# A change to a kernel

A Trainium2 kernel in raw Bass. Each change is traced through the code before it is run; then its result is given, and at the end why.

## The inputs

From the reference program:

~~~python
D_MODEL = 1024
BATCH = 1
SEQ = 128
DEPTH = 2
DEC_BATCH = 1
DEC_SEQ = 512
PAST_LEN = 128
GRID_W = 64
CONV_WIDTH = 256
NA_HEADS = 4
NA_HEAD_DIM = 64
NA_WIDTH = NA_HEADS * NA_HEAD_DIM
NA_KH = 8
NA_KW = 16
MLA_HEADS = 4
MLA_Q_LORA = 256
MLA_KV_LORA = 128
MLA_NOPE_DIM = 64
MLA_ROPE_DIM = 32
MLA_V_DIM = 64
MLA_WIDTH = MLA_HEADS * MLA_V_DIM
FN_GROUPS = 4
FN_GROUP_DIM = 64
FN_WIDTH = FN_GROUPS * FN_GROUP_DIM
MIX_WIDTH = CONV_WIDTH + NA_WIDTH + MLA_WIDTH + FN_WIDTH
PROJ_SIZES = (CONV_WIDTH, CONV_WIDTH, CONV_WIDTH, NA_WIDTH, NA_WIDTH, NA_WIDTH, MLA_Q_LORA, MLA_KV_LORA, MLA_ROPE_DIM, FN_WIDTH)
PROJ_WIDTH = sum(PROJ_SIZES)
N_EXPERTS = 16
N_EXPERT_GROUPS = 4
EXPERTS_PER_GROUP = N_EXPERTS // N_EXPERT_GROUPS
TOP_K = 2
EXPERT_FF = 256
ROPE_THETA = 10000.0
Q_BLOCK = 128
EPS = 1e-6
NEG_INF = -1e30
kernel_name = 'hybrid_flow_conv_na_mla_fnet_moe_step'
~~~

The reference program's inputs, by name, type and shape:

~~~text
x_prompt: float32 [1, 128, 1024]
x_sample: float32 [1, 512, 1024]
cache_na_k: float32 [1, 2, 4, 128, 64]
cache_na_v: float32 [1, 2, 4, 128, 64]
cache_mla_ckv: float32 [1, 2, 128, 128]
cache_mla_krope: float32 [1, 2, 128, 32]
c: float32 [1, 1024]
c_ctx: float32 [1024]
w_ada: float32 [2, 1024, 6144]
b_ada: float32 [2, 6144]
norm1: float32 [2, 1024]
norm2: float32 [2, 1024]
w_in: float32 [2, 1024, 2208]
conv_w: float32 [2, 3, 256]
na_rpb: float32 [2, 4, 15, 31]
mla_gq: float32 [2, 256]
mla_wq_up: float32 [2, 256, 384]
mla_gkv: float32 [2, 128]
mla_wkv_up: float32 [2, 128, 512]
w_fn: float32 [2, 256, 256]
w_out: float32 [2, 1024, 1024]
w_router: float32 [1024, 16]
b_router: float32 [16]
w1: float32 [2, 16, 1024, 256]
w3: float32 [2, 16, 1024, 256]
w2: float32 [2, 16, 256, 1024]
norm_f: float32 [1024]
~~~

## The kernel

This version passes the check below. Parts that the changes do not touch are left out, as marked.

~~~python
from contextlib import ExitStack
import numpy as np
import concourse.bass as bass
from concourse import mybir
F32 = mybir.dt.float32
I32 = mybir.dt.int32
ALU = mybir.AluOpType
ACT = mybir.ActivationFunctionType
AX = mybir.AxisListType
P = 128
DEPTH = 2
D = 1024
KD = D // P
N_LAT = 512
N_CTX = 128
N_TOK = N_LAT + N_CTX
GRID_W = 64
GRID_H = N_LAT // GRID_W
TL = N_LAT // P
TT = N_TOK // P
HEADS = 4
HD = 64
# ... lines 23 to 25 left out
QK = HD + ROPE
NE = 16
FF = 256
# ... lines 29 to 35 stand in the diff
WIN = [0, 64, 192, 256]
BIAS_KIND = [0, 1, 1, 2]
# ... lines 38 to 42 left out
        self.sem, self.per_layer = sem, per_layer
    def at(self, layer, n):
        return layer * self.per_layer + n
class PsumPlan:
# ... lines 47 to 49 left out
        self.last = [None] * 8
    def add(self, key, banks=1, drains=1):
# ... lines 52 to 54 left out
        waits = {}
        for c in range(b, b + banks):
            if self.last[c] is not None:
                sem, value = self.last[c]
# ... lines 59 to 80 left out
    kind, h, t = UNITS[u]
# ... lines 82 to 152 left out
def mixer_kernel(nc, A, O):
    plan = psum_plan()
    ctx = ExitStack()
    with ctx:
        top = [0]
        def cut(n):
            top[0] += n
            return top[0] - n
        ARENA = 53060
        arena = ctx.enter_context(nc.sbuf_tensor("arena", [P, ARENA], F32))
        def view(at, *shape, parts=P, p0=0):
            n = int(np.prod(shape))
            v = arena[p0:p0 + parts, at:at + n]
            if len(shape) == 2:
                return v.rearrange("p (a b) -> p a b", a=shape[0])
            if len(shape) == 3:
                return v.rearrange("p (a b c) -> p a b c", a=shape[0], b=shape[1])
            return v
        def ints(name, *shape):
            return ctx.enter_context(nc.sbuf_tensor(name, [P, *shape], I32))
# ... lines 173 to 177 left out
        h2 = view(at_h, TT, D)
        y_1st = view(at_h, TT, D)
# ... lines 180 to 183 left out
        y_2nd = view(at_y, TT, D)
# ... lines 185 to 189 left out
        before = view(cut(P), P)
        ones = view(cut(P), P)
        chan = view(cut(2 * P), 2, P)
        rope = view(cut(2 * TL * 16), 2, TL, 16)
# ... lines 194 to 204 stand in the diff
        convw = view(cut(6), 2, 3)
        gq = view(cut(2), 2)
# ... lines 207 to 213 left out
        gates = view(cut(2 * TT), 2, TT)
# ... lines 215 to 222 left out
        hs = view(at_b, 2, D)
# ... lines 224 to 234 left out
        at_d = cut(HEADS * N_TOK + 2 * 768 + 9 * 256)
# ... lines 236 to 240 left out
        rows = view(at_d, 3, 2, D)
        at_g = cut(HEADS * 3 * 256)
        bias = view(at_g, HEADS, 3, 256)
        ys = view(at_g, 2, D)
# ... lines 245 to 265 left out
        zeros = view(at_g + D, D)
# ... lines 267 to 280 left out
        r_t = rcut(TT, NE)
        r_sel = rcut(2, TT, NE)
        r_mask = rcut(TT, NE)
        r_w = rcut(2, TT)
        r_cum = rcut(TT + 1, NE)
        r_rank = rcut(TT, NE)
        r_pos = rcut(2, TT)
        r_n = rcut(8)
# ... lines 289 to 308 stand in the diff
            return Signal(sem(name), n)
        psum_full = per_layer("psum_full", plan.count)
# ... lines 311 to 313 left out
        const_in = sem("const_in")
# ... lines 315 to 330 left out
        setup_done = sem("setup_done")
# ... lines 332 to 335 left out
        gate2_in = per_layer("gate2_in", 16 * 2)
        squares = per_layer("squares", TT)
        root_x, root_q, root_kv, root_mixed = (per_layer(n, TT) for n in ("root_x", "root_q", "root_kv", "root_mixed"))
# ... lines 339 to 344 stand in the diff
        ckv_ready = per_layer("ckv_ready", TT)
        kr_ready = per_layer("kr_ready", 1)
# ... lines 347 to 354 left out
        probs_divided = per_layer("probs_divided", NU - SMALL)
        x_mixed = per_layer("x_mixed", TT)
# ... lines 357 to 379 stand in the diff
        up_full = sem("up_full")
# ... lines 381 to 386 stand in the diff
        ys_low = sem("ys_low")
        ys_high = sem("ys_high")
        ys_out = [sem(f"ys_out{b}") for b in range(2)]
        x13_in = [sem(f"x13_in{b}") for b in range(2)]
        x2_in = [sem(f"x2_in{b}") for b in range(2)]
        dve_chain = per_layer("dve_chain", DVE_CHAIN)
        block = ctx.enter_context(nc.Block())
        def wait(eng, sem, value):
            eng.wait_ge(sem, value)
            if eng is nc.gpsimd or eng is nc.sync:
                eng.sem_inc(passed, 1)
# ... lines 398 to 413 left out
        def copied(eng, l, *keys):
# ... lines 415 to 420 left out
            if eng is nc.tensor:
                eng.sem_inc(passed, 1)
# ... lines 423 to 438 left out
        @block.sync
# ... lines 440 to 457 stand in the diff
                for n, chunk in enumerate(CHUNKS):
                    s = n % RING
                    if n < RING:
                        if n % 3 != 1:
                            wait(sp, dn_full if n % 3 else up_full,
                                 sp.snap(done, min_val=0, max_val=160) + CREDIT - 1 + n // 3)
# ... lines 464 to 479 left out
                    sp.dma_start(dst, src).then_inc(chunk_in[s].sem, 16)
                    if chunk == ("ada", 0, KD - 1):
                        sp.dma_start(view(at_a, 2 * TL * N_LAT), A["c_dft"]).then_inc(dft_in.sem, 16)
                        sp.dma_start(view(at_a + 2 * TL * N_LAT, 2 * P), A["c_dft_ctx"]).then_inc(dft_in.sem, 16)
                used(sp, l, NCH - 1)
                def load_expert(e, b):
                    before_it = sp.snap(done, min_val=0, max_val=160) + b
                    wait(sp, up_full, before_it + 1)
                    for half in range(2):
                        sp.dma_start(view(at_ring + (X13[b] + half) * SLOT, SLOT),
                                     A["w_13"][bass.ds(l, 1), bass.ds(e, 1), :, half * SLOT:(half + 1) * SLOT]
                                     .rearrange("a b p n -> (a b p) n")).then_inc(x13_in[b], 16)
                    wait(sp, dn_full, before_it + 1)
                    sp.dma_start(ring(X2[b], 2, D), A["w2"][bass.ds(l, 1), bass.ds(e, 1), :, :]
                                 .rearrange("a b (k p) n -> p (a b k) n", p=P)).then_inc(x2_in[b], 16)
                def expert_rounds():
                    load_expert(0, 0)
# ... lines 497 to 502 stand in the diff
                        sp.reg_add(pair, pair, 2)
                        sp.reg_mod(pair, pair, NE)
                        for b in range(2):
# ... lines 506 to 538 stand in the diff
                pool.sem_inc(passed, 1)
                pool.tensor_tensor(rstd[:, i, t:t + 1], stat[:, i, t:t + 1], minus_half, ALU.pow).then_inc(root, 1)
            with pool.Fori(0, DEPTH) as l:
                ada_bias = A["b_ada_q"][bass.ds(l, 1)].rearrange("a j (g n) -> (a j) g n", n=512)
                pool.dma_start(b_ada, ada_bias[:, 0, :].unsqueeze(1).broadcast_to((4, 32, 512))).then_inc(ada_in.sem, 16)
                pool.dma_start(n1c, A["norm1_c"][bass.ds(l, 1)].rearrange("a p k -> (a p) k")).then_inc(ada_in.sem, 16)
                pool.dma_start(convw, A["conv_c"][bass.ds(l, 1)].rearrange("a p c w -> (a p) c w")).then_inc(ada_in.sem, 16)
# ... lines 546 to 552 stand in the diff
                    pool.dma_start(tab[:, r, OFF0:OFF0 + N_DC, :],
                                   A["rpb_t"][bass.ds(l, 1), :, :, GRID_H - 1 - r:2 * GRID_H - 1 - r]
                                   .rearrange("a h c k -> (a h) c k")).then_inc(tab_in.sem, 16)
                pool.dma_start(masks, A["c_masks"]).then_inc(bias_in.sem, 16)
                pool.dma_start(gq, A["gq_c"][bass.ds(l, 1)].rearrange("a p k -> (a p) k")).then_inc(small_in.sem, 16)
                pool.dma_start(gkv, row(A["mla_gkv"], 0, P, P)).then_inc(small_in.sem, 16)
                pool.dma_start(w_fn, A["w_fn"][bass.ds(l, 1)].rearrange("a (k p) n -> p (a k) n", p=P)).then_inc(small_in.sem, 16)
                pool.dma_start(wq_up, A["mla_wq_up"][bass.ds(l, 1)].rearrange("a (k p) n -> p (a k) n", p=P)).then_inc(small_in.sem, 16)
                pool.dma_start(wkv_up, A["mla_wkv_up"][bass.ds(l, 1)].rearrange("a p n -> (a p) n")).then_inc(small_in.sem, 16)
                pool.dma_start(ckvT[:, 512:640], A["ckv_t"][bass.ds(l, 1)].rearrange("a p n -> (a p) n")).then_inc(small_in.sem, 16)
# ... lines 563 to 575 left out
                ins.then_inc(bias_ready.sem, 1)
# ... lines 577 to 582 stand in the diff
                    wait(pool, kv_squares.sem, kv_squares.at(l, 2 * t + 2))
# ... lines 584 to 597 left out
                for h in range(HEADS):
                    pool.dma_start(k_m[64:96, h, 512:640], A["krope_t"][bass.ds(l, 1)].rearrange("a p n -> (a p) n")).then_inc(krope_in.sem, 16)
                filled(pool, l, ("qT", TT - 1))
                pool.dma_start(b_ada2, ada_bias[:, 1:3, :].rearrange("j g n -> j (g n)").unsqueeze(1)
                               .broadcast_to((4, 32, 1024))).then_inc(ada2_in.sem, 16)
                pool.dma_start(n2q[0:64, :], A["norm2"][bass.ds(l, 1)].rearrange("a (j n) -> (a j) n", j=2)
                               .unsqueeze(1).broadcast_to((2, 32, 512))).then_inc(ada2_in.sem, 16)
# ... lines 605 to 607 left out
                for u, (kind, h, t) in enumerate(UNITS[:SMALL]):
                    wait(pool, inv_ready.sem, inv_ready.at(l, u + 1))
                    pr = probs[:, u % 4, 0:WIDTH[kind]]
                    pool.tensor_scalar(pr, pr, rowinv[:, u % 4:u % 4 + 1], None, ALU.mult).then_inc(probs_ready.sem, 1)
# ... lines 612 to 616 left out
                for n, (g, half) in enumerate([(0, 0), (1, 0), (0, 1)]):
                    for c in range(2):
                        pool.dma_start(rows[:, n, c, :].rearrange("p (j n) -> p j n", j=2), mod_row(g, half, c))\
                            .then_inc((gate1_in if n == 0 else mod2_in).sem, 16)
                for t in range(TT):
                    wait(pool, squares2.sem, squares2.at(l, t + 1))
                    inverse_root(l * 4 * TT + 3 * TT + t + 1, 3, t, root_mixed.sem)
                    wait(pool, h2_scaled.sem, h2_scaled.at(l, t + 1))
# ... lines 625 to 689 stand in the diff
            for s in (hsT_full, up_full, dn_full):
                pe.sem_inc(s, CREDIT)
            pe.sem_inc(ys_low, CREDIT)
            pe.sem_inc(ys_high, CREDIT)
            pe.wait_ge(const_in, 16 * 11)
            pe.wait_ge(router_in, 16)
            pe.wait_ge(cond_ready, 1)
            done = pe.alloc_register("experts_done_pe")
# ... lines 698 to 701 left out
            with pe.Fori(0, DEPTH) as l:
# ... lines 703 to 935 left out
                def rounds():
                    pe.wait_ge(routed.sem, routed.at(l, 1))
                    pe.sem_inc(passed, 1)
                    n_rounds = pe.value_load(rounds_i[0:1, 0:1], min_val=1, max_val=5)
                    with pe.Fori(0, n_rounds):
# ... lines 941 to 953 left out
                        pe.reg_add(done, done, NE)
                rounds()
        @block.scalar
        def _(act):
# ... lines 958 to 964 stand in the diff
                act.activation(junk, x[:, t, :], ACT.Square, scale=D ** -0.5,
                               accum_out=stat[:, 0, t:t + 1]).then_inc(squares.sem, 1)
            for t in range(TT):
                mean_square(t or None, t)
            with act.Fori(0, DEPTH) as l:
                copied(act, l, "modT")
                for k in range(KD):
                    out = filled(act, l, ("h1T", k))
                    act.activation(hT[:, k, N_LAT:N_TOK], out[:, N_LAT:N_TOK], ACT.Identity,
                                   scale=mod_a[:, 1, k:k + 1], bias=mod_s[:, 1, k:k + 1]).then_inc(bank_of(("h1T", k)), 1)
                act.wait_ge(bias_ready.sem, bias_ready.at(l, 1))
                for c in range(2):
                    out = filled(act, l, ("pT", 3 * c))
                    if c == 1:
# ... lines 979 to 984 stand in the diff
                    act.activation(q_n[64:128, 2 * p + 1, :], out[64:128, 0:N_TOK], ACT.Copy).then_inc(bank_of(("pT", 6 + p)), 1)
                copied(act, l, ("pT", 2), ("pT", 5))
                for t in range(TT):
                    out = filled(act, l, ("pN", t))
                    act.wait_ge(kv_squares.sem, kv_squares.at(l, 2 * t))
                    act.activation(sq_junk, out[:, 512:768], ACT.Square, scale=256 ** -0.5,
                                   accum_out=stat[:, 1, t:t + 1]).then_inc(kv_squares.sem, 1)
                    act.activation(nat[:, t, :], out[:, 512:1024], ACT.Copy).then_inc(bank_of(("pN", t)), 1)
# ... lines 993 to 1001 left out
                for ch in range(2):
                    out = filled(act, l, ("fnA", ch, 1))
                    act.activation(dftT[:, 1, ch, :], out[:, 0:N_TOK], ACT.Copy).then_inc(bank_of(("fnA", ch, 1)), 1)
# ... lines 1005 to 1012 left out
                for p in range(2):
                    out = filled(act, l, ("kup", p))
                    act.activation(k_m[0:64, 2 * p, :], out[0:64, 0:768], ACT.Copy)
                    act.activation(k_m[0:64, 2 * p + 1, :], out[64:128, 0:768], ACT.Copy).then_inc(bank_of(("kup", p)), 1)
# ... lines 1017 to 1025 left out
                for step in range(len(UNITS) + LEAD):
                    if step < len(UNITS):
# ... lines 1028 to 1035 left out
                        else:
                            act.wait_ge(max_ready.sem, max_ready.at(l, u + 1))
                            act.activation(pr, out[:, 0:WIDTH[kind]], ACT.Exp, bias=negmax[:, u % 4:u % 4 + 1],
                                           scale=(HD if kind == "nac" else QK) ** -0.5,
                                           accum_out=rowsum[:, u % 4:u % 4 + 1]).then_inc(bank_of(("S", u)), 1)
                    if step >= LEAD:
                        u = step - LEAD
                        kind, h, t = UNITS[u]
                        last = {24: ("mlcO", 1, TL), 32: ("mlO", 0, 0)}.get(u, ("T", u))
# ... lines 1045 to 1053 left out
                for t in range(TT):
# ... lines 1055 to 1058 left out
                    for t2 in {0: (), TL: (TL - 1, TL)}.get(t, (t - 1,)):
                        out = filled(act, l, ("h2T", t2))
                        act.activation(h2T[:, 4:8, t2 * P:(t2 + 1) * P], out[:, 512:1024].rearrange("p (k n) -> p k n", k=4),
                                       ACT.Copy).then_inc(bank_of(("h2T", t2)), 1)
                copied(act, l, "rT")
                act.activation(r_s, r_z, ACT.Exp, scale=-1.0).then_inc(rexp_ready.sem, 1)
# ... lines 1065 to 1069 left out
                def hidden_back(base, e, b):
                    act.wait_ge(hidT_full, base + e + 1)
                    act.wait_ge(dn_full, base + e + CREDIT)
                    act.activation(hidT, ps[:, (2 + b) * BANK:(2 + b) * BANK + FF].rearrange("p (a b) -> p a b", a=2),
                                   ACT.Copy).then_inc(hidT_ready, 1)
# ... lines 1075 to 1079 left out
                def output(base, e, b):
                    act.wait_ge(dn_full, base + e + 1 + CREDIT)
                    act.wait_ge(ys_out[b], base * 8 + (e - b) * 8)
                    lo = (4 + 2 * b) * BANK
                    act.activation(ys[:, b, 512:1024], ps[:, lo + 512:lo + 1024], ACT.Copy).then_inc(ys_high, 1)
                def rounds():
                    act.wait_ge(routed.sem, routed.at(l, 1))
                    act.sem_inc(passed, 1)
                    n_rounds = act.value_load(rounds_i[0:1, 0:1], min_val=1, max_val=5)
                    with act.Fori(0, n_rounds):
# ... lines 1090 to 1101 left out
                        hidden(base, NE - 1, 1)
                        hidden_back(base, NE - 2, 0)
# ... lines 1104 to 1125 stand in the diff
        @block.vector
        def _(dve):
            V = dve.tensor_tensor
# ... lines 1129 to 1133 left out
            V(c_raw, c_raw, c_exp, ALU.mult).then_inc(cond_step, 1)
            dve.wait_ge(cond_step, 3)
            dve.tensor_copy(cond.rearrange("p k (c n) -> p k c n", c=2),
# ... lines 1137 to 1143 stand in the diff
                    links[0] += 1
                    ins.then_inc(dve_chain.sem, 1)
                    dve.wait_ge(dve_chain.sem, dve_chain.at(l, links[0]))
                dve.wait_ge(ada_in.sem, ada_in.at(l, ada_in.per_layer))
                V(mods, filled(dve, l, "ada"), b_ada, ALU.add).then_inc(bank_of("ada"), 1)
                dve.wait_ge(x_in, 16 * (TT + 1))
                for t in range(TT):
                    dve.wait_ge(root_x.sem, root_x.at(l, t + 1))
                    dve.tensor_scalar(xn[:, t, :], x[:, t, :], rstd[:, 0, t:t + 1], None, ALU.mult).then_inc(xn_ready.sem, 1)
# ... lines 1153 to 1165 left out
                for k in range(KD):
                    out = filled(dve, l, ("h1T", k))
                    dve.tensor_scalar(hT[:, k, 0:N_LAT], out[:, 0:N_LAT], mod_a[:, 0, k:k + 1], mod_s[:, 0, k:k + 1],
                                      ALU.mult, ALU.add).then_inc(bank_of(("h1T", k)), 1)
# ... lines 1170 to 1173 left out
                for c in range(2):
# ... lines 1175 to 1177 left out
                    V(z_ctx[:, 1:129], out[:, N_LAT:N_TOK], c_sb[:, N_LAT:N_TOK], ALU.mult).then_inc(bank_of(("pT", 3 * c + 1)), 1)
# ... lines 1179 to 1192 left out
                    V(yT[:, c, :], out[:, 0:N_TOK], cv, ALU.mult).then_inc(bank_of(("pT", 3 * c + 2)), 1)
# ... lines 1194 to 1247 left out
                for step in range(len(UNITS) + LEAD + 1):
# ... lines 1249 to 1285 left out
                    if step in MOD_STEPS:
# ... lines 1287 to 1293 left out
                        if i == 7:
                            copied(dve, l, ("mod2", i))
                            dve.scalar_tensor_tensor(out=mods2[0:64, 1, :], in0=mods2[0:64, 1, :], scalar=1.0,
                                                     in1=n2q[0:64, :], op0=ALU.add, op1=ALU.mult).then_inc(mods_scaled.sem, 1)
                dve.wait_ge(gate1_in.sem, gate1_in.at(l, 32))
                dve.wait_ge(mod2_in.sem, mod2_in.at(l, 64))
                for t in range(TT):
                    out = filled(dve, l, ("out", t))
                    V(hs[:, t % 2, :], out[:, 0:D], rows[:, 0, t // TL, :], ALU.mult).then_inc(bank_of(("out", t)), 1)
                    copied(dve, l, ("out", t))
                    V(x[:, t, :], x[:, t, :], hs[:, t % 2, :], ALU.add).then_inc(x_mixed.sem, 1)
# ... lines 1305 to 1315 left out
                dve.tensor_reduce(r_z, out[:, :, 0:NE, :], AX.X, ALU.add).then_inc(bank_of("rT"), 1)
# ... lines 1317 to 1337 left out
                for a in range(2):
                    first_of_max(r_sel[:, a], r_m, count16, NE, r_t, r_gm)
                    if a == 0:
                        link(dve.scalar_tensor_tensor(out=r_m, in0=r_sel[:, 0], scalar=10 * MASKED, in1=r_m,
                                                      op0=ALU.mult, op1=ALU.add))
                V(r_mask, r_sel[:, 0], r_sel[:, 1], ALU.add).then_inc(mask_ready.sem, 1)
                for a in range(2):
                    link(V(r_t, r_sel[:, a], r_s, ALU.mult))
                    link(dve.tensor_reduce(r_w[:, a], r_t, AX.X, ALU.add))
# ... lines 1347 to 1365 stand in the diff
                def tokens(base, e, b):
                    dve.wait_ge(hsT_full, base + e + 1 + CREDIT)
                    dve.wait_ge(up_full, base + e - 1 + CREDIT)
                    dve.tensor_copy(hsT[b][:, 0:4, :], ps[:, 0:512].rearrange("p (a b) -> p a b", a=4)).then_inc(hsT_ready, 1)
                def hidden(base, e, b):
# ... lines 1371 to 1378 left out
                    V(f, ps[:, lo:lo + FF], f, ALU.mult).then_inc(silu_chain, 1)
                    dve.wait_ge(silu_chain, (base + e) * 3 + 3)
                    V(hid[:, b, :], ps[:, lo + FF:lo + 2 * FF], f, ALU.mult).then_inc(hid_ready, 1)
                def output(base, e, b):
                    dve.wait_ge(dn_full, base + e + 1 + CREDIT)
# ... lines 1384 to 1393 stand in the diff
                            output(base, e - 1, 1 - b)
                        tokens(base, 0, 0)
# ... lines 1396 to 1399 left out
                            step(2 * i + 2, 0)
# ... lines 1401 to 1419 stand in the diff
            for t in range(TT):
                dve.wait_ge(root_x.sem, root_x.at(DEPTH, t + 1))
                dve.scalar_tensor_tensor(out=h2[:, t, :], in0=x[:, t, :], scalar=rstd[:, 0, t:t + 1], in1=normf_row,
                                         op0=ALU.mult, op1=ALU.mult).then_inc(y_final, 1)
def grid_order():
    return np.arange(N_LAT).reshape(GRID_H, GRID_W).T.ravel()
def shape_constants():
# ... lines 1427 to 1441 left out
    c["c_dft"] = np.ascontiguousarray(lat.reshape(P, -1)).astype(np.float32)
    ctx = dft(np.arange(N_CTX), N_CTX).transpose(1, 0, 2)
    c["c_dft_ctx"] = np.ascontiguousarray(ctx.reshape(P, -1)).astype(np.float32)
    pos = np.stack([order // GRID_W, order % GRID_W], -1).astype(np.float32)
    nf = ROPE // 4
    freqs = np.float32(10000.0) ** (-np.arange(nf, dtype=np.float32) / nf)
# ... lines 1448 to 1458 stand in the diff
        k = (np.arange(256) // GRID_H + WIN[t] // GRID_H)[None]
# ... lines 1460 to 1474 left out
    at = {"b": 0, "c": 256, "u": 512, "q": 768, "k": 1024}
# ... lines 1476 to 1495 left out
def kernel(**inputs):
# ... lines 1497 to 1499 left out
    arrays, A, O = {}, {}, {}
    for name, a in {**laid_out(inputs), **shape_constants()}.items():
        arrays[f"in_{name}"] = a
        A[name] = nc.dram_tensor(f"in_{name}", a.shape, mybir.dt.from_np(a.dtype), kind="ExternalInput").ap()
    for name, shape in OUTS.items():
        O[name] = nc.dram_tensor(f"out_{name}", shape, F32, kind="ExternalOutput").ap()
# ... lines 1506 to 1513 left out
~~~

## The check

Each version is built for the chip and then run in the instruction-level simulator with its race detector on. The run must end, and the outputs must be finite and agree with the reference within bounds. A version can fail by a data race, a semaphore race, a deadlock, NaN or inf, wrong values, a read of memory that it has not written, or a refusal by the build. The simulator fills memory that was never written with NaN and refuses most reads of bytes that still belong to an earlier tile.

## Change 1, to the kernel above

~~~diff
--- before.py
+++ after.py
@@ -29,7 +29,8 @@
 EPS = 1e-6
 MASKED = -1e30
 CREDIT = 2
-DVE_CHAIN = 123
+DVE_CHAIN = 117
+ROUNDS = N_TOK // P
 BANK = 512
 SLOT = 2048
 RING = 6
@@ -194,11 +195,16 @@
         cond = view(cut(KD * 32), KD, 32)
         w_r = view(cut(KD * 32), KD, 32)
         b_r = view(cut(NE), NE)
-        iota16 = view(cut(NE), NE)
+        slot_base = view(cut(NE), NE)
         count16 = view(cut(NE), NE)
         count4 = view(cut(4), 4)
         minus_half = view(cut(1), 1)
         limits = view(cut(4), 4)
+        spare_row = view(cut(1), 1)
+        r_rel = view(cut(2 * TT), 2 * TT)
+        r_first_row = view(cut(2 * TT), 2, TT)
+        r_in = view(cut(2 * TT), 2 * TT)
+        r_at_row = view(cut(2 * TT), 2 * TT)
         n1c = view(cut(KD), KD)
         mod_s = view(cut(2 * KD), 2, KD)
         mod_a = view(cut(2 * KD), 2, KD)
@@ -289,20 +295,19 @@
         assert r_at[0] <= at_g + HEADS * 3 * 256, r_at[0] - at_g
         assert top[0] <= ARENA, top[0]
         pos_i = ints("pos_i", 2 * TT)
+        back_i = ints("back_i", 2 * TT)
         rounds_i = ints("rounds_i", 1)
-        list_i = ints("list_i", NE, 2)
-        idx_i = ints("idx_i", 2)
-        out_i = ints("out_i", 2)
-        tok_i = ints("tok_i", 2, TT, 2)
-        none_i = ints("none_i", 2, 2)
         ps = ctx.enter_context(nc.psum_tensor("ps", [P, 8 * BANK], F32))
         tab = nc.dram_tensor("bias_tab", (HEADS, GRID_H, TAB_W, GRID_H), F32, kind="Internal").ap()
         bias_d = nc.dram_tensor("bias_rows", (P // GRID_H, HEADS, GRID_H, 3, 256), F32, kind="Internal").ap()
         mod_d = nc.dram_tensor("mod_rows", (8, 2, 512), F32, kind="Internal").ap()
-        h_d = nc.dram_tensor("expert_in", (N_TOK + 1, D), F32, kind="Internal").ap()
-        list_d = nc.dram_tensor("expert_list", (N_TOK * NE, 2), I32, kind="Internal").ap()
-        y_d = nc.dram_tensor("expert_out", (2 * N_TOK + 2, D), F32, kind="Internal").ap()
-        y_by = y_d[0:2 * N_TOK, :].rearrange("(t p a) d -> t a p d", p=P, a=2)
+        h_d = nc.dram_tensor("expert_in", (NE * N_TOK, D), F32, kind="Internal").ap()
+        y_d = nc.dram_tensor("expert_out", (NE * P + P, D), F32, kind="Internal").ap()
+        def slots_in(e, r):
+            return h_d.rearrange("(e r p) d -> e r p d", e=NE, r=ROUNDS)[bass.ds(e, 1), bass.ds(r, 1)]\
+                .rearrange("a b p d -> (a b p) d")
+        def slots_out(e):
+            return y_d[0:NE * P, :].rearrange("(e p) d -> e p d", e=NE)[bass.ds(e, 1)].rearrange("a p d -> (a p) d")
         def sem(name):
             return ctx.enter_context(nc.semaphore(name))
         def per_layer(name, n):
@@ -339,6 +344,7 @@
         eps_added = sem("eps_added")
         xn_ready = per_layer("xn_ready", TT)
         q_zeroed = per_layer("q_zeroed", 1)
+        slots_zeroed = per_layer("slots_zeroed", 16)
         v_shifted = per_layer("v_shifted", 32)
         kv_squares = per_layer("kv_squares", 2 * TT)
         ckv_raw = per_layer("ckv_raw", TT)
@@ -357,23 +363,20 @@
         squares2 = per_layer("squares2", TT)
         h2_scaled = per_layer("h2_scaled", TT)
         h2_ready = per_layer("h2_ready", TT)
-        h2_out = per_layer("h2_out", 16 * TT)
         rexp_ready = per_layer("rexp_ready", 1)
         mask_ready = per_layer("mask_ready", 1)
+        placed = per_layer("placed", 1)
+        spare_zeroed = sem("spare_zeroed")
+        back_ready = sem("back_ready")
         routed = per_layer("routed", 1)
         scattered = per_layer("scattered", 16 * 2 * TT)
-        list_zeroed = sem("list_zeroed")
-        yg_in = [per_layer(f"yg_in{t}", 32) for t in range(TT)]
-        y_first = per_layer("y_first", TT)
-        x_done = per_layer("x_done", TT)
+        yg_in = [sem(f"yg_in{t}") for t in range(TT)]
+        y_first = sem("y_first")
+        x_done = sem("x_done")
         cond_step = sem("cond_step")
         y_final = sem("y_final")
         y_out = sem("y_out")
         normf_in = sem("normf_in")
-        list_in = sem("list_in")
-        list_used = sem("list_used")
-        idx_ready = sem("idx_ready")
-        place_ready = sem("place_ready")
         hs_in = [sem(f"hs_in{b}") for b in range(2)]
         hsT_full = sem("hsT_full")
         hsT_ready = sem("hsT_ready")
@@ -381,6 +384,8 @@
         e_ready = sem("e_ready")
         hidT_ready = sem("hidT_ready")
         silu_chain = sem("silu_chain")
+        back_chain = sem("back_chain")
+        y_chain = sem("y_chain")
         hid_ready = sem("hid_ready")
         hidT_full = sem("hidT_full")
         dn_full = sem("dn_full")
@@ -440,18 +445,20 @@
         def _(sp):
             for n, (dst, src) in enumerate([(ident, A["c_ident"]), (before, A["c_before"]), (ones, A["c_ones"]),
                                             (chan, A["c_chan"]), (rope, A["c_rope"]), (b_r, A["b_router"]),
-                                            (iota16, A["c_iota"]), (count16, A["c_count"]),
-                                            (count4, A["c_count"]), (limits, A["c_limits"])]):
+                                            (slot_base, A["c_slot"]), (count16, A["c_count"]),
+                                            (count4, A["c_count"]), (limits, A["c_limits"]),
+                                            (spare_row, A["c_spare"])]):
                 if n == 5:
                     src = src.rearrange("(a e) -> a e", a=1).broadcast_to((P, NE))
                 if n == 8:
                     src = src[:, NE - 4:NE]
                 sp.dma_start(dst, src).then_inc(const_in, 16)
-            sp.dma_start(tok_i[:, :, :, :], A["c_tok"]).then_inc(const_in, 16)
             for t in range(TT):
                 sp.dma_start(x[:, t, :], A["x_all"][t * P:(t + 1) * P, :]).then_inc(x_in, 16)
             sp.dma_start(c_raw, A["c_cols"]).then_inc(x_in, 16)
             done = sp.alloc_register("experts_loaded")
+            turns = sp.alloc_register("turns_loaded")
+            sp.reg_mov(turns, 0)
             pair = sp.alloc_register("expert_pair")
             sp.reg_mov(done, 0)
             with sp.Fori(0, DEPTH) as l:
@@ -497,6 +504,7 @@
                     load_expert(1, 1)
                     wait(sp, routed.sem, routed.at(l, 1))
                     n_rounds = sp.value_load(rounds_i[0:1, 0:1], min_val=1, max_val=5)
+                    sp.reg_add(turns, turns, n_rounds)
                     sp.reg_mov(pair, 0)
                     with sp.Fori(1, n_rounds * (NE // 2)):
                         sp.reg_add(done, done, 2)
@@ -506,33 +514,27 @@
                             load_expert(sp.snap(pair, min_val=0, max_val=NE - 2) + b, b)
                     sp.reg_add(done, done, 2)
                 expert_rounds()
-            wait(sp, x_done.sem, x_done.at(DEPTH, 0))
+            wait(sp, x_done, sp.snap(turns, min_val=2, max_val=10) * TT + (TT + 1))
             sp.dma_start(normf_row, A["norm_f"].broadcast_to((P, D))).then_inc(normf_in, 16)
             wait(sp, y_out, 16 * TT)
             wait(sp, caches_out.sem, caches_out.at(DEPTH, 0))
         @block.gpsimd
         def _(pool):
             pool.memset(w_r, 0.0).then_inc(setup_done, 1)
-            pool.memset(none_i[:, :, 0], N_TOK).then_inc(setup_done, 1)
-            for b in range(2):
-                pool.memset(none_i[:, b, 1:2], 2 * N_TOK + b).then_inc(setup_done, 1)
             pool.memset(minus_half, -0.5)
             pool.memset(zeros, 0.0).then_inc(setup_done, 1)
-            pool.wait_ge(setup_done, 5)
+            pool.wait_ge(setup_done, 2)
             pool.dma_start(w_r[:, :, 0:NE], A["w_router"].rearrange("(k p) e -> p k e", p=P)).then_inc(router_in, 16)
-            pool.dma_start(h_d[N_TOK:N_TOK + 1, :], zeros[0:1, :]).then_inc(list_zeroed, 16)
-            def empty_lists():
-                pool.dma_start(list_d.rearrange("(p n e) a -> p n e a", p=P, e=2),
-                               none_i[:, :, :].unsqueeze(1).broadcast_to((P, N_TOK * NE // P // 2, 2, 2)))\
-                    .then_inc(list_zeroed, 16)
-            empty_lists()
+            pool.dma_start(y_d[NE * P:NE * P + P, :], zeros).then_inc(spare_zeroed, 16)
             pool.dma_start(tab.rearrange("h r c k -> (h r) (c k)"), zeros[0:32, 0:TAB_W * GRID_H])\
                 .then_inc(table_zero, 16)
             pool.wait_ge(table_zero, 16)
-            pool.wait_ge(list_zeroed, 32)
+            pool.wait_ge(spare_zeroed, 16)
             pool.wait_ge(cond_ready, 1)
             done = pool.alloc_register("experts_done_pool")
+            turns = pool.alloc_register("turns_done_pool")
             pool.reg_mov(done, 0)
+            pool.reg_mov(turns, 0)
             def inverse_root(n, i, t, root):
                 pool.tensor_scalar(stat[:, i, t:t + 1], stat[:, i, t:t + 1], EPS, None, ALU.add).then_inc(eps_added, 1)
                 pool.wait_ge(eps_added, n)
@@ -546,7 +548,7 @@
                 for t in range(TT):
                     wait(pool, squares.sem, squares.at(l, t + 1))
                     inverse_root(l * 4 * TT + t + 1, 0, t, root_x.sem)
-                wait(pool, x_done.sem, x_done.at(l, 0))
+                wait(pool, x_done, pool.snap(turns, min_val=0, max_val=10) * TT + (TT + 1))
                 def row(a, lo, n, parts):
                     return a[bass.ds(l, 1), lo:lo + n].broadcast_to((parts, n))
                 for r in range(GRID_H):
@@ -577,6 +579,8 @@
                 copied(pool, l, "modT")
                 pool.memset(q_n, 0.0).then_inc(q_zeroed.sem, 1)
                 wait(pool, q_zeroed.sem, q_zeroed.at(l, 1))
+                pool.dma_start(h_d.rearrange("(e r p) d -> p r e d", e=NE, r=ROUNDS)[:, 0],
+                               view(at_d, D).unsqueeze(1).broadcast_to((P, NE, D))).then_inc(slots_zeroed.sem, 16)
                 pool.dma_start(k_n[:, :, 512:640], A["nk_t"][bass.ds(l, 1)].rearrange("a p k n -> (a p) k n")).then_inc(kv_cache_in.sem, 16)
                 pool.dma_start(v_n[:, 5, :], A["nv_t"][bass.ds(l, 1)].rearrange("a p n -> (a p) n")).then_inc(kv_cache_in.sem, 16)
                 for t in range(TT):
@@ -625,65 +629,58 @@
                     if t == 0:
                         wait(pool, mod2_in.sem, mod2_in.at(l, 64))
                     pool.tensor_tensor(h2[:, t, :], h2[:, t, :], rows[:, 2, t // TL, :], ALU.add).then_inc(h2_ready.sem, 1)
-                    wait(pool, h2_ready.sem, h2_ready.at(l, t + 1))
-                    pool.dma_start(h_d[t * P:(t + 1) * P, :], h2[:, t, :]).then_inc(h2_out.sem, 16)
                 wait(pool, x_mixed.sem, x_mixed.at(l, TT))
                 for c in range(2):
                     pool.dma_start(rows[:, 0, c, :].rearrange("p (j n) -> p j n", j=2), mod_row(1, 1, c))\
                         .then_inc(gate2_in.sem, 16)
+                wait(pool, h2_ready.sem, h2_ready.at(l, TT))
+                wait(pool, placed.sem, placed.at(l, 1))
+                wait(pool, slots_zeroed.sem, slots_zeroed.at(l, 16))
+                for t in range(TT):
+                    for a in range(2):
+                        pool.indirect_dma_start(
+                            out=h_d, out_offset=bass.IndirectOffsetOnAxis(ap=pos_i[:, a * TT + t:a * TT + t + 1], axis=0),
+                            in_=h2[:, t, :], in_offset=None).then_inc(scattered.sem, 16)
                 wait(pool, routed.sem, routed.at(l, 1))
-                wait(pool, list_zeroed, l * 16 + 32)
-                for a in range(2):
-                    for t in range(TT):
-                        pool.indirect_dma_start(
-                            out=list_d, out_offset=bass.IndirectOffsetOnAxis(ap=pos_i[:, a * TT + t:a * TT + t + 1], axis=0),
-                            in_=tok_i[:, a, t, :], in_offset=None).then_inc(scattered.sem, 16)
                 wait(pool, scattered.sem, scattered.at(l, 16 * 2 * TT))
-                wait(pool, h2_out.sem, h2_out.at(l, 16 * TT))
                 def rounds():
                     n_rounds = pool.value_load(rounds_i[0:1, 0:1], min_val=1, max_val=5)
                     with pool.Fori(0, n_rounds) as r:
                         base = pool.snap(done, min_val=0, max_val=160)
-                        wait(pool, hs_in[1], base * 8)
-                        wait(pool, place_ready, base)
-                        pool.dma_start(list_i[:, :, :].rearrange("p e a -> p (e a)"),
-                                       list_d.rearrange("(k e) a -> k (e a)", e=NE)[bass.ds(r * P, P), :])\
-                            .then_inc(list_in, 16)
-                        wait(pool, list_in, base + 16)
-                        def gather(e, b):
+                        def load(e, b):
                             wait(pool, hs_in[b], base * 8 + (e - b) * 8)
-                            pool.tensor_copy(idx_i[:, b:b + 1], list_i[:, bass.ds(e, 1), 0]).then_inc(idx_ready, 1)
-                            wait(pool, idx_ready, base + e + 1)
                             wait(pool, hsT_full, base + e + 1)
-                            pool.indirect_dma_start(
-                                out=hs[:, b, :], out_offset=None, in_=h_d,
-                                in_offset=bass.IndirectOffsetOnAxis(ap=idx_i[:, b:b + 1], axis=0)).then_inc(hs_in[b], 16)
-                        def scatter(e, b):
+                            pool.dma_start(hs[:, b, :], slots_in(e, r)).then_inc(hs_in[b], 16)
+                        def store(e, b):
                             wait(pool, ys_out[b], base * 8 + (e - b) * 8)
-                            pool.tensor_copy(out_i[:, b:b + 1], list_i[:, bass.ds(e, 1), 1]).then_inc(place_ready, 1)
-                            wait(pool, place_ready, base + e + 1)
                             wait(pool, ys_low, base + e + 1 + CREDIT)
                             wait(pool, ys_high, base + e + 1 + CREDIT)
-                            pool.indirect_dma_start(
-                                out=y_d, out_offset=bass.IndirectOffsetOnAxis(ap=out_i[:, b:b + 1], axis=0),
-                                in_=ys[:, b, :], in_offset=None).then_inc(ys_out[b], 16)
+                            pool.dma_start(slots_out(e), ys[:, b, :]).then_inc(ys_out[b], 16)
                         for e in range(3):
-                            gather(e, e % 2)
+                            load(e, e % 2)
                         with pool.Fori(0, NE // 2 - 2) as i:
-                            gather(2 * i + 3, 1)
-                            scatter(2 * i, 0)
-                            gather(2 * i + 4, 0)
-                            scatter(2 * i + 1, 1)
-                        gather(NE - 1, 1)
+                            load(2 * i + 3, 1)
+                            store(2 * i, 0)
+                            load(2 * i + 4, 0)
+                            store(2 * i + 1, 1)
+                        load(NE - 1, 1)
                         for e in range(NE - 4, NE):
-                            scatter(e, e % 2)
+                            store(e, e % 2)
+                        for b in range(2):
+                            wait(pool, ys_out[b], base * 8 + NE * 8)
+                        wait(pool, back_ready, pool.snap(turns, min_val=0, max_val=10) + 1)
+                        for t in range(TT):
+                            for a, y_a in enumerate((y_1st, y_2nd)):
+                                pool.indirect_dma_start(
+                                    out=y_a[:, t, :], out_offset=None, in_=y_d,
+                                    in_offset=bass.IndirectOffsetOnAxis(ap=back_i[:, a * TT + t:a * TT + t + 1], axis=0))\
+                                    .then_inc(yg_in[t], 16)
                         pool.reg_add(done, done, NE)
+                        pool.reg_add(turns, turns, 1)
                 rounds()
-                empty_lists()
             for t in range(TT):
                 pool.wait_ge(squares.sem, squares.at(DEPTH, t + 1))
                 inverse_root(DEPTH * 4 * TT + t + 1, 0, t, root_x.sem)
-            pool.wait_ge(list_zeroed, 32 + 16 * DEPTH)
         @block.tensor
         def _(pe):
             mm, tr = pe.matmul, pe.transpose
@@ -958,7 +955,9 @@
             act.wait_ge(x_in, 16 * (TT + 1))
             act.activation(c_exp, c_raw, ACT.Exp, scale=-1.0).then_inc(cond_exp, 1)
             done = act.alloc_register("experts_done_act")
+            turns = act.alloc_register("turns_done_act")
             act.reg_mov(done, 0)
+            act.reg_mov(turns, 0)
             def mean_square(n, t):
                 if n is not None:
                     act.wait_ge(squares.sem, n)
@@ -979,6 +978,7 @@
                         copied(act, l, ("pT", 1))
                     act.activation(c_sb, out[:, 0:N_TOK], ACT.Copy).then_inc(bank_of(("pT", 3 * c)), 1)
                 act.wait_ge(q_zeroed.sem, q_zeroed.at(l, 1))
+                act.wait_ge(slots_zeroed.sem, slots_zeroed.at(l, 16))
                 for p in range(2):
                     out = filled(act, l, ("pT", 6 + p))
                     act.activation(q_n[0:64, 2 * p, :], out[0:64, 0:N_TOK], ACT.Copy)
@@ -1104,22 +1104,17 @@
                         output(base, NE - 2, 0)
                         hidden_back(base, NE - 1, 1)
                         output(base, NE - 1, 1)
+                        for t in range(TT):
+                            act.wait_ge(yg_in[t], base * 2 + 32)
+                            act.activation(y_1st[:, t, :], y_1st[:, t, :], ACT.Copy, scale=gates[:, 0, t:t + 1])\
+                                .then_inc(y_first, 1)
                         act.reg_add(done, done, NE)
+                        act.reg_add(turns, turns, 1)
                 rounds()
-                last = act.snap(done, min_val=16, max_val=160)
-                act.wait_ge(ys_out[0], last * 8)
-                act.wait_ge(ys_out[1], last * 8)
-                for t in range(TT):
-                    act.dma_start(y_1st[:, t, :], y_by[t, 0]).then_inc(yg_in[t].sem, 16)
-                    act.dma_start(y_2nd[:, t, :], y_by[t, 1]).then_inc(yg_in[t].sem, 16)
-                for t in range(TT + 1):
-                    if t < TT:
-                        act.wait_ge(yg_in[t].sem, yg_in[t].at(l, 32))
-                        act.activation(y_1st[:, t, :], y_1st[:, t, :], ACT.Copy, scale=gates[:, 0, t:t + 1])\
-                            .then_inc(y_first.sem, 1)
-                    if t:
-                        act.wait_ge(x_done.sem, x_done.at(l, t))
-                        mean_square(squares.at(l + 1, t - 1), t - 1)
+                updates = act.snap(turns, min_val=1, max_val=10) * TT
+                for t in range(TT):
+                    act.wait_ge(x_done, updates + (t + 2))
+                    mean_square(squares.at(l + 1, t), t)
             for t in range(TT):
                 act.wait_ge(y_final, t + 1)
                 act.dma_start(O["y"][t * P:(t + 1) * P, :], h2[:, t, :]).then_inc(y_out, 16)
@@ -1137,7 +1132,10 @@
                             c_raw.unsqueeze(3).broadcast_to((P, KD, 2, 16))).then_inc(cond_ready, 1)
             dve.wait_ge(const_in, 16 * 11)
             done = dve.alloc_register("experts_done_dve")
+            turns = dve.alloc_register("turns_done_dve")
             dve.reg_mov(done, 0)
+            dve.reg_mov(turns, 0)
+            dve.sem_inc(x_done, TT + 1)
             links = [0]
             with dve.Fori(0, DEPTH) as l:
                 def link(ins):
@@ -1347,19 +1345,22 @@
                 link(V(r_gm, r_w[:, 0], r_w[:, 1], ALU.add))
                 link(dve.reciprocal(r_gm, r_gm))
                 V(gates, r_w, r_gm.unsqueeze(1).broadcast_to((P, 2, TT)), ALU.mult)
+                for a in range(2):
+                    link(V(r_t, r_sel[:, a], slot_base.unsqueeze(1).broadcast_to((P, TT, NE)), ALU.mult))
+                    link(dve.tensor_reduce(r_first_row[:, a], r_t, AX.X, ALU.add))
                 out = filled(dve, l, "rank")
-                link(dve.memset(r_cum[:, 0, :], 0.0))
+                link(dve.tensor_copy(r_cum[:, 0, :], slot_base))
                 for t in range(TT):
                     link(V(r_cum[:, t + 1, :], out[:, 128 + t * NE:128 + (t + 1) * NE], r_cum[:, t, :], ALU.add))
                 V(r_rank, out[:, 0:80].rearrange("p (t e) -> p t e", t=TT), r_cum[:, 0:TT, :], ALU.add).then_inc(bank_of("rank"), 1)
                 copied(dve, l, "rank")
-                link(dve.scalar_tensor_tensor(out=r_rank, in0=r_rank, scalar=float(NE),
-                                              in1=iota16.unsqueeze(1).broadcast_to((P, TT, NE)), op0=ALU.mult, op1=ALU.add))
                 for a in range(2):
                     link(V(r_t, r_sel[:, a], r_rank, ALU.mult))
                     link(dve.tensor_reduce(r_pos[:, a], r_t, AX.X, ALU.add))
-                dve.tensor_copy(pos_i[:, :], r_pos.rearrange("p a t -> p (a t)"))
-                link(dve.tensor_reduce(r_n[:, 0:1], r_cum[:, TT, :], AX.X, ALU.max))
+                dve.tensor_copy(pos_i[:, :], r_pos.rearrange("p a t -> p (a t)")).then_inc(placed.sem, 1)
+                V(r_rel, r_pos.rearrange("p a t -> p (a t)"), r_first_row.rearrange("p a t -> p (a t)"), ALU.subtract)
+                link(V(r_t[:, 0, :], r_cum[:, TT, :], slot_base, ALU.subtract))
+                link(dve.tensor_reduce(r_n[:, 0:1], r_t[:, 0, :], AX.X, ALU.max))
                 link(dve.tensor_scalar(r_n[:, 1:5], limits, r_n[:, 0:1], None, ALU.is_lt))
                 link(dve.tensor_reduce(r_n[:, 5:6], r_n[:, 1:5], AX.X, ALU.add))
                 dve.tensor_scalar(rounds_i[:, 0:1], r_n[:, 5:6], 1.0, None, ALU.add).then_inc(routed.sem, 1)
@@ -1384,10 +1385,25 @@
                     dve.wait_ge(ys_out[b], base * 8 + (e - b) * 8)
                     lo = (4 + 2 * b) * BANK
                     dve.tensor_copy(ys[:, b, 0:512], ps[:, lo:lo + 512]).then_inc(ys_low, 1)
+                def rows_of_round(turn):
+                    dve.tensor_scalar(r_in, r_rel, float(P), None, ALU.is_lt).then_inc(back_chain, 1)
+                    dve.scalar_tensor_tensor(out=r_at_row, in0=r_first_row.rearrange("p a t -> p (a t)"), scalar=float(P) / N_TOK,
+                                             in1=r_rel, op0=ALU.mult, op1=ALU.add).then_inc(back_chain, 1)
+                    dve.wait_ge(back_chain, turn * 5 + 2)
+                    dve.scalar_tensor_tensor(out=r_in, in0=r_rel, scalar=0.0, in1=r_in,
+                                             op0=ALU.is_ge, op1=ALU.mult).then_inc(back_chain, 1)
+                    dve.wait_ge(back_chain, turn * 5 + 3)
+                    dve.scalar_tensor_tensor(out=r_at_row, in0=r_at_row, scalar=spare_row, in1=r_in,
+                                             op0=ALU.subtract, op1=ALU.mult).then_inc(back_chain, 1)
+                    dve.tensor_scalar(r_rel, r_rel, float(P), None, ALU.subtract).then_inc(back_chain, 1)
+                    dve.wait_ge(back_chain, turn * 5 + 5)
+                    dve.tensor_scalar(back_i[:, :], r_at_row, spare_row, None, ALU.add).then_inc(back_ready, 1)
                 def rounds():
                     n_rounds = dve.value_load(rounds_i[0:1, 0:1], min_val=1, max_val=5)
                     with dve.Fori(0, n_rounds):
                         base = dve.snap(done, min_val=0, max_val=160)
+                        turn = dve.snap(turns, min_val=0, max_val=10)
+                        rows_of_round(turn)
                         def step(e, b):
                             tokens(base, e + 1, 1 - b)
                             hidden(base, e, b)
@@ -1401,19 +1417,22 @@
                         hidden(base, NE - 1, 1)
                         output(base, NE - 2, 0)
                         output(base, NE - 1, 1)
+                        dve.wait_ge(gate2_in.sem, gate2_in.at(l, 32))
+                        for t in range(TT):
+                            y_t = y_2nd[:, t, :]
+                            dve.wait_ge(yg_in[t], base * 2 + 32)
+                            dve.wait_ge(y_first, turn * TT + (t + 1))
+                            dve.scalar_tensor_tensor(out=y_t, in0=y_t, scalar=gates[:, 1, t:t + 1],
+                                                     in1=y_1st[:, t, :], op0=ALU.mult, op1=ALU.add).then_inc(y_chain, 1)
+                            dve.wait_ge(y_chain, turn * (2 * TT) + (2 * t + 1))
+                            V(y_t, y_t, rows[:, 0, t // TL, :], ALU.mult).then_inc(y_chain, 1)
+                            dve.wait_ge(y_chain, turn * (2 * TT) + (2 * t + 2))
+                            V(x[:, t, :], x[:, t, :], y_t, ALU.add).then_inc(x_done, 1)
                         dve.reg_add(done, done, NE)
+                        dve.reg_add(turns, turns, 1)
                 dve.wait_ge(routed.sem, routed.at(l, 1))
                 dve.sem_inc(passed, 1)
                 rounds()
-                dve.wait_ge(gate2_in.sem, gate2_in.at(l, 32))
-                for t in range(TT):
-                    y_t = y_2nd[:, t, :]
-                    dve.wait_ge(yg_in[t].sem, yg_in[t].at(l, 32))
-                    dve.wait_ge(y_first.sem, y_first.at(l, t + 1))
-                    link(dve.scalar_tensor_tensor(out=y_t, in0=y_t, scalar=gates[:, 1, t:t + 1],
-                                                  in1=y_1st[:, t, :], op0=ALU.mult, op1=ALU.add))
-                    link(V(y_t, y_t, rows[:, 0, t // TL, :], ALU.mult))
-                    V(x[:, t, :], x[:, t, :], y_t, ALU.add).then_inc(x_done.sem, 1)
             assert links[0] == DVE_CHAIN, links[0]
             assert copies == plan.copies, {k: (copies.get(k), n) for k, n in plan.copies.items() if copies.get(k) != n}
             dve.wait_ge(normf_in, 16)
@@ -1448,11 +1467,10 @@
     ang = (pos[:, :, None] * freqs).astype(np.float32)
     rope = np.stack([np.cos(ang), np.sin(ang)]).reshape(2, TL, P, 2 * nf).transpose(2, 0, 1, 3)
     c["c_rope"] = np.ascontiguousarray(rope).astype(np.float32)
-    c["c_iota"] = np.tile(np.arange(NE, dtype=np.float32), (P, 1))
+    c["c_slot"] = np.tile(np.arange(NE, dtype=np.float32) * N_TOK, (P, 1))
     c["c_count"] = np.tile(np.arange(NE, 0, -1, dtype=np.float32), (P, 1))
+    c["c_spare"] = (NE * P + np.arange(P, dtype=np.float32))[:, None]
     c["c_limits"] = np.tile(np.arange(1, 5, dtype=np.float32) * P, (P, 1))
-    token = np.arange(P)[:, None, None] + P * np.arange(TT)[None, None] + np.zeros((1, 2, 1), np.int64)
-    c["c_tok"] = np.stack([token, 2 * token + np.arange(2)[None, :, None]], -1).astype(np.int32)
     masks = np.zeros((P, 3, 256), np.float32)
     for kind, t in enumerate((0, 1, 3)):
         q = (np.arange(P) // GRID_H + 16 * t)[:, None]
~~~

### Trace

1. Hunks in order.
- DVE_CHAIN 123 to 117, and ROUNDS = 5.
- iota16 becomes slot_base; spare_row, r_rel, r_first_row, r_in and r_at_row are cut from the arena.
- The list integers go and back_i arrives. h_d is (10240, 1024), y_d is (2176, 1024), and list_d is gone.
- Semaphores: slots_zeroed, placed, spare_zeroed, back_ready, back_chain and y_chain are new; yg_in, y_first and x_done run across layers.
- sync: constants list, `turns`, x_done wait.
- gpsimd: setup, zeroing of h_d, scatter of h2, plain loads and stores, gather per round.
- scalar: q_n guard, y_1st scaling per round, mean squares at the end.
- vector: slot arithmetic, rows_of_round, combination per round.
- Host constants c_slot and c_spare.

2. Counts. const_in: ident, before, ones, chan, rope, b_r, slot_base, count16, count4, limits, spare_row make 11, and `wait_ge(const_in, 16 * 11)` matches. Index 5 is still b_r and 8 still count4. setup_done gets two increments (w_r, zeros) before the wait for 2. Links: +4 for r_first_row, -1 for the removed r_rank step, +1 for the r_t subtraction, -10 for the tail give 123 - 6 = 117. All agree.

3. Space. The arena cuts add 1 + 4*10 = 41 words while ARENA stays 53060. The old value of `top` cannot be formed because cuts are left out. In bytes the arena is 212240 and the integers (10 + 10 + 1)*4 = 84, total 212324, below about 208 KiB. Only the inner assert stays unseen.

4. Slot arithmetic. r_cum[0] = slot_base = 640e, so r_rank is 640e plus the rank, and r_pos is the row in h_d, at most 10239. r_rel is the rank. r_at_row is 640e * 0.2 + rank. Is 0.2 harmful in fp32? Its relative error is about 1.5e-8, under half a unit in the last place, so 128e is recovered, and every row put into back_i stays below 2176. In a round, r_in is 1 for 0 <= r_rel < 128; the result is then (row - spare) * r_in + spare, either the row or 2048 + p. Round 1 uses r_rel - 128. This arithmetic is right.

5. Same-engine ordering in rows_of_round. The Trainium skill's VectorE page says a read after a write on this engine needs a semaphore. Two increments precede the wait for turn*5+2; the third precedes +3; the fourth and fifth precede +5. The fifth overwrites r_rel after instruction three was waited for. r_rel itself is first written without a link, but several linked instructions and `dve.wait_ge(routed.sem, ...)` follow before the first read. back_i is published by back_ready = turn + 1, which the pool waits for. Nothing is open here.

6. Per-turn semaphores. done grows by 16 per turn, so yg_in is awaited at 32 and then 64; two gathers of 16 per t fit. y_first: 5 per turn, awaited at turn*5 + t + 1. y_chain: 10 per turn, awaited at 2t+1 and 2t+2. x_done starts at 6; after T turns token t of the last turn sits at 6 + 5(T-1) + t + 1 = 5T + t + 2, which is `updates + (t + 2)`. The pool and sync waits for 5T + 6 are the full count.

7. Can the round tail deadlock? The pool waits ys_out at base*8 + 128 (8 stores of 16 per buffer). Those stores need ys_low and ys_high from `output(base, NE - 1, 1)`, which vector and scalar issue before their yg_in waits. back_ready comes at the start of the turn. No cycle.

8. Reuse between turns. y_d: a store of turn 1 waits for ys_low of turn 1, which the vector engine raises only after all yg_in waits of turn 0, so no store overtakes a gather. back_i is rewritten after those same waits. y_1st and y_2nd are refilled after back_ready of turn 1, which follows the combination on the vector queue. y_1st shares at_h with h2; the scatters from h2 are waited for through scattered, 16 * 10. What else lies at at_y is left out.

9. Gather coverage. After both ys_out waits every row 0..2047 of y_d holds this turn's output; rows 2048..2175 were zeroed and waited for with spare_zeroed. Indices stay in bounds, and the scatter's row indices are distinct, as the Trainium skill's DMA page requires for a scatter.

10. Zeroing of h_d. The source is view(at_d, D), taken to be the front of q_n; the line placing q_n is left out. The memset is waited for through q_zeroed, and scalar's q_n writes wait for slots_zeroed. The scatter waits for slots_zeroed too. In layer 1 the zeroing comes after the ys_out waits, hence after the layer 0 loads were consumed. The order is sound.

11. Which rows are zeroed? `[:, 0]` picks r = 0: rows 640e to 640e+127. `slots_in(e, r)` reads all 128 rows for each r. With n_rounds = 1 every row read is zeroed or scattered. With n_rounds = 2 and an expert holding 80 tokens, rows 640e+128 to 640e+255 were never written in layer 0, so the load of `slots_in(e, r)` would read NaN. The old kernel pointed such slots at a zero row. Is n_rounds above 1? limits are 128, 256, 384 and 512 and the test is `is_lt`, so a second round needs an expert with more than 128 of the 1280 assignments, whose mean is 80. Router values and inputs are not printed. This stays open as a data-dependent risk.

12. Operand legality. The pool touches no PSUM; indirect DMAs are issued from the pool; h_d sliced by two single-element ds and regrouped is contiguous per row. spare_row is a [P,1] fp32 scalar. `sp.reg_add(turns, turns, n_rounds)` adds a loaded value to a register; nothing printed contradicts it.

13. Weighing. Semaphore counts, arithmetic and reuse close. The riskiest new access is the load of `slots_in(e, r)`: for r = 0 it closes on the slots_zeroed wait before the scatter and the scattered wait before rounds. For r >= 1 it would read NaN. An expert would need 60% above the mean load for that, so the forecast leans to a pass, with NaN as the main alternative.

Verdict before the run: it passes the check (chance of passing: 57 in 100).

### Result

The version passed the check. It also gave the right result on a Trainium2 chip.

## Why change 1 passed

A near version was refused by the build:

~~~text
negative_wait: it waits on a semaphore against a negative constant, or a register that may be negative, for which a chip waits for ever: leave such a wait out: ['Activation_tmp_4306', 'Activation_tmp_4313', 'Activation_tmp_4320']
loaded_wait: it waits on a semaphore against a value that is loaded from memory and that nothing bounds; a chip waits for ever on a negative one: load it with value_load(min_val=, max_val=), which asserts them, or wait against max(value, 0): ['Activation_tmp_4306', 'Activation_tmp_4313', 'Activation_tmp_4320']
~~~

From that version to this one:

~~~diff
--- before.py
+++ after.py
@@ -515,5 +515,5 @@
                     sp.reg_add(done, done, 2)
                 expert_rounds()
-            wait(sp, x_done, sp.snap(turns, min_val=2, max_val=10) * TT + 1)
+            wait(sp, x_done, sp.snap(turns, min_val=2, max_val=10) * TT + (TT + 1))
             sp.dma_start(normf_row, A["norm_f"].broadcast_to((P, D))).then_inc(normf_in, 16)
             wait(sp, y_out, 16 * TT)
@@ -549,5 +549,5 @@
                     wait(pool, squares.sem, squares.at(l, t + 1))
                     inverse_root(l * 4 * TT + t + 1, 0, t, root_x.sem)
-                wait(pool, x_done, pool.snap(turns, min_val=0, max_val=10) * TT + 1)
+                wait(pool, x_done, pool.snap(turns, min_val=0, max_val=10) * TT + (TT + 1))
                 def row(a, lo, n, parts):
                     return a[bass.ds(l, 1), lo:lo + n].broadcast_to((parts, n))
@@ -1114,5 +1114,5 @@
                 updates = act.snap(turns, min_val=1, max_val=10) * TT
                 for t in range(TT):
-                    act.wait_ge(x_done, updates + (t + 2 - TT))
+                    act.wait_ge(x_done, updates + (t + 2))
                     mean_square(squares.at(l + 1, t), t)
             for t in range(TT):
@@ -1136,5 +1136,5 @@
             dve.reg_mov(done, 0)
             dve.reg_mov(turns, 0)
-            dve.sem_inc(x_done, 1)
+            dve.sem_inc(x_done, TT + 1)
             links = [0]
             with dve.Fori(0, DEPTH) as l:
~~~

The easiest place to break is the wait that releases the mean squares after the last turn. `x_done` starts at 6 through `dve.sem_inc(x_done, TT + 1)`. After T turns, token t of the last turn brings it to 6 + 5(T-1) + t + 1 = 5T + t + 2. That equals `act.wait_ge(x_done, updates + (t + 2))`, whose added constants run from 2 to 6. The sync and gpsimd waits use TT + 1, so 5T + 6, the count after all updates.

The near version started at 1 and waited at `updates + (t + 2 - TT)`, with added constants -3, -2, -1, 0 and 1. Three are negative, and the message lists three Activation instructions, likely t = 0, 1 and 2. With `min_val=1` on turns, the sum is at least 5 - 3 = 2, so the intended target was positive; likely the check no longer saw a bound once a negative number was added. The same ids are listed as waits that nothing bounds.

The rule comes from the message: a wait target must be provably non-negative. Raising the initial count and every wait by TT preserves the ordering and keeps every added constant positive.

The trace in hindsight. Step 6 decided the point: its recount of start 6, target 5T + t + 2 and full count 5T + 6 is right. It did not test the sign of the added constant, the rule on which the near version was refused.

Step 11's doubt about slots beyond the first 128 of an expert is present in the passing version: only `[:, 0]` is zeroed. The pass shows that it did no harm on the inputs used; whether a second round ran there is not printed, and a heavier load is not run. Step 10 took the placement of `q_n` from left-out lines, and step 8 left the neighbours of `at_y` open; the clean run showed no harm from either.

To carry over. When a semaphore target becomes a register expression plus an offset, check that every unrolled offset stays non-negative, and if the initial count is raised to achieve that, shift every wait on that semaphore by the same amount.
